# A change to a kernel

A Trainium2 kernel in Tile. Each change is traced through the code before it is run; then its result is given, and at the end why.

## The inputs

From the reference program:

~~~python
D_MODEL = 2048
BATCH = 1
SEQ = 128
DEPTH = 1
DEC_BATCH = 1
DEC_SEQ = 512
PAST_LEN = 128
GRID_W = 64
N_HEADS = 8
QK_NOPE_DIM = 128
ROPE_DIM = 64
V_DIM = 128
KV_RANK = 256
ATTN_W = N_HEADS * V_DIM
CONV_W = D_MODEL - ATTN_W
CONV_K = 3
Q_COLS = N_HEADS * (QK_NOPE_DIM + ROPE_DIM)
IN_COLS = Q_COLS + KV_RANK + ROPE_DIM + 3 * CONV_W
D_FF = -(-8 * D_MODEL // (3 * 256)) * 256
Q_BLOCK = 128
ROPE_THETA = 10000.0
EPS = 1e-6
kernel_name = "hybrid_mla_shortconv_diffusion_step"
_drawn_inputs = setup_inputs
def setup_inputs(seed: int = 0) -> dict:
    key = jax.random.key(seed)
    ks = jax.random.split(key, 24)
    f32 = jnp.float32
    def nrm(k, shape, s=1.0):
        return jax.random.normal(k, shape, f32) * s
    def gain(k, shape):
        return 1.0 + 0.05 * jax.random.normal(k, shape, f32)
    return {
        'x_prompt': nrm(ks[0], (BATCH, SEQ, D_MODEL)),
        'x_sample': nrm(ks[1], (DEC_BATCH, DEC_SEQ, D_MODEL)),
        'cache_ckv': nrm(ks[2], (DEC_BATCH, DEPTH, PAST_LEN, KV_RANK)),
        'cache_krope': nrm(ks[3], (DEC_BATCH, DEPTH, PAST_LEN, ROPE_DIM)),
        'c': nrm(ks[4], (DEC_BATCH, D_MODEL)),
        'c_ctx': nrm(ks[5], (D_MODEL,)),
        'w_ada': nrm(ks[6], (DEPTH, D_MODEL, 6 * D_MODEL), 0.5 * D_MODEL ** -0.5),
        'b_ada': nrm(ks[7], (DEPTH, 6 * D_MODEL), 0.02),
        'g_norm1': gain(ks[8], (DEPTH, D_MODEL)),
        'w_in': nrm(ks[9], (DEPTH, D_MODEL, IN_COLS), D_MODEL ** -0.5),
        'g_kv': gain(ks[10], (DEPTH, KV_RANK)),
        'w_uk': nrm(ks[11], (DEPTH, KV_RANK, N_HEADS, QK_NOPE_DIM), KV_RANK ** -0.5),
        'w_uv': nrm(ks[12], (DEPTH, KV_RANK, N_HEADS, V_DIM), KV_RANK ** -0.5),
        'w_conv': nrm(ks[13], (DEPTH, CONV_K, CONV_W), CONV_K ** -0.5),
        'g_attn_out': gain(ks[14], (DEPTH, ATTN_W)),
        'g_conv_out': gain(ks[15], (DEPTH, CONV_W)),
        'w_out': nrm(ks[16], (DEPTH, D_MODEL, D_MODEL), D_MODEL ** -0.5),
        'g_norm2': gain(ks[17], (DEPTH, D_MODEL)),
        'w_gate_up': nrm(ks[18], (DEPTH, D_MODEL, 2 * D_FF), D_MODEL ** -0.5),
        'w_down': nrm(ks[19], (DEPTH, D_FF, D_MODEL), D_FF ** -0.5),
        'g_final': gain(ks[20], (D_MODEL,)),
    }
def setup_inputs(seed=0):
    import zlib
    import numpy as np
    out = dict(_drawn_inputs(seed))
    spreads = {}
    factors = {'cache_krope': 3.351, 'g_attn_out': 5.654, 'g_conv_out': 5.62, 'g_norm2': 4.099}
    for name, (base, spread) in spreads.items():
        noise = np.random.default_rng([zlib.crc32(name.encode()), seed]).standard_normal(out[name].shape)
        drawn = base * np.exp(spread * noise) if base else spread * noise
        out[name] = __import__('jax').numpy.asarray(drawn.astype(out[name].dtype))
    for name, factor in factors.items():
        out[name] = (out[name] * factor).astype(out[name].dtype)
    return out
~~~

## The kernel

This version passes the check below. Parts that the changes do not touch are left out, as marked.

~~~python
from contextlib import ExitStack
import numpy as np
import concourse.bacc as bacc
import concourse.bass as bass
import concourse.tile as tile
from concourse import mybir
from concourse.bass_utils import run_bass_kernel_spmd
F32 = mybir.dt.float32
F32R = mybir.dt.float32r
AF = mybir.ActivationFunctionType
ALU = mybir.AluOpType
AX = mybir.AxisListType
P = 128
D = 2048
KT = D // P
NH = 8
NOPE = 128
ROPE = 64
KVR = 256
CW = 1024
# ... lines 21 to 37 stand in the diff
    n = 0
    for name, w in names:
        _OFF[name] = (n, n + w)
        n += w
    return n
NFIRST = _columns(("bada1", 2 * 32), ("g1", 2 * KT), ("gkv", 2), ("ctx", 2 * P), ("ctxkr", P), ("sel", 4))
NCONST = _columns(("bada2", 2 * 64), ("g2", 2 * KT), ("gattn", 8), ("gconv", 8), ("gfin", KT), ("wconv", 24), ("ident", P))
# ... lines 45 to 65 stand in the diff
        return tagged(name, shape, bufs)
    def psA():
        return psum.tile([P, 2, 512], F32, name="psA", tag="psA", bufs=2)
    def psB():
        return psum.tile([P, 512], F32, name="psB", tag="psB", bufs=4)
    def sam(t):
        return t[:, :, 0:256]
    def pro(t):
        return t[:, :, 256:320]
    def row(t):
        return t[:, :, 0:320]
    def two(ap, n):
        return ap.rearrange("p (j n) -> p j n", j=2)
    PARTS = ((0, sam), (1, pro))
    def last_of(engine):
        return next(i for i in reversed(nc.cur_bb.bb.instructions) if i.engine == engine.engine)
    class after:
        def __init__(self, *ins):
            self.c = [tc.issue_after(i) for i in ins]
        def __enter__(self):
            for c in self.c:
                c.__enter__()
        def __exit__(self, *e):
            for c in self.c:
                c.__exit__(*e)
    def split(hi, lo, src):
        A.copy(hi, src)
        return V.tensor_tensor(lo, src, hi.bitcast(F32), op=ALU.subtract)
    def split_mul(hi, lo, src, s):
# ... lines 95 to 107 stand in the diff
            for j in halves:
                newest[T] = T.matmul(out[:, j, 0:n], w[p], x[q][:, j, 0:n], start=first and i == 0, stop=last and i == 2).ins
    def fetch(dst, src):
        with after(newest[nc.sync]):
            newest[nc.sync] = nc.sync.dma_start(dst, src).ins
    newest = {}
    cc = pool.tile([P, KT, 2], F32, name="cc")
    newest[nc.sync] = nc.sync.dma_start(cc, a["cc"]).ins
    const = pool.tile([P, NCONST], F32, name="const")
    const1 = R(F32, (P, NFIRST))
    def cst(name, *dims):
        lo, hi = _OFF[name]
        ap = (const1 if name in ("bada1", "g1", "gkv", "ctx", "ctxkr", "sel") else const)[:, lo:hi]
        if len(dims) == 2:
            ap = ap.rearrange("p (a b) -> p a b", a=dims[0])
        return ap
    ident = cst("ident")
    bada = cst("bada2", 64, 2)
# ... lines 126 to 129 left out
    sc = pool.tile([P, KT, 2], F32, name="sc")
# ... lines 131 to 135 left out
    mod2 = pool.tile([P, 64, 2], F32, name="mod2")
    def rstd(ssq, width, halves=(0, 1), out=None, wide=False):
# ... lines 138 to 140 left out
        ps = {j: pa[:, j, 0:320] if wide else psB()[:, 0:320] for j in halves}
        for j in halves:
            T.matmul(ps[j], ones, ssq[:, j, :], start=True, stop=True)
        for j in halves:
            A.activation(t[:, j, :], ps[j], AF.Ln, bias=eps, scale=1.0 / width)
            V.tensor_scalar(v[:, j, :], ps[j], 1.0 / width, EPS, op0=ALU.mult, op1=ALU.add)
        hs = slice(halves[0], halves[-1] + 1)
        vv, tt, oo = v[:, hs, :], t[:, hs, :], out[:, hs, :]
        A.activation(oo, tt, AF.Exp, scale=-0.5)
        V.tensor_tensor(tt, oo, oo, op=ALU.mult)
        V.scalar_tensor_tensor(tt, tt, -0.5, vv, op0=ALU.mult, op1=ALU.mult)
        V.scalar_tensor_tensor(oo, tt, 1.5, oo, op0=ALU.add, op1=ALU.mult)
        return out
    def add_sq(acc, t, first, e=G):
        if first:
            A.activation(acc, t, AF.Square)
        else:
            q = T2()
            qv = q if len(t.shape) == 3 else q[:, 0, :]
            A.activation(qv, t, AF.Square)
            e.tensor_tensor(acc, acc, qv, op=ALU.add)
    def ada1(g):
# ... lines 163 to 173 stand in the diff
                for j in range(4):
                    T.matmul(pb[32 * j:32 * j + 32, 0:P], scp[:, 4 * q + 2 * i + j // 2, :],
                             ws[i][:, j // 2, (j % 2) * P:(j % 2 + 1) * P], start=q + i == 0, stop=q + i == 4)
        if g == 0:
            fetch(const1, a["const1"])
        ev = small([P, 256], "ev", 1)
        A.copy(ev[:, 0:P], pb[:, 0:P])
        T.matmul(pb[:, 256:260], ev[:, 0:P], cst("sel"), start=True, stop=True)
        b = cst("bada1").rearrange("p (s k v) -> p k s v", s=2, v=2)[:, g]
# ... lines 183 to 200 stand in the diff
        yield
        with after(newest[T]):
            pb = psB()
            for v in range(2):
                for j in range(4):
                    T.matmul(pb[32 * j:32 * j + 32, v * P:(v + 1) * P], ones[:, 0:32], acc[v][:, j * P:(j + 1) * P],
                             start=True, stop=True)
            ev = small([P, 256], "ev", 1)
            A.copy(ev, pb[:, 0:256])
        yield
        with after(newest[T]):
            for v in range(2):
                T.transpose(pb[:, 256 + v * P:256 + (v + 1) * P], ev[:, v * P:(v + 1) * P], ident)
            col = pb[:, 256:512].rearrange("p (v j x) -> p j v x", v=2, j=4)[:, :, :, 0]
            fs = slice(4 * b, 4 * b + 4)
            V.tensor_tensor(mod2[:, fs, :], col, bada[:, 4 * b:4 * b + 4, :], op=ALU.add)
            if 8 <= b < 12:
                g = cst("g2", KT, 2)[:, 4 * (b - 8):4 * (b - 8) + 4, :]
                V.scalar_tensor_tensor(mod2[:, fs, :], mod2[:, fs, :], 1.0, g, op0=ALU.add, op1=ALU.mult)
    def ada2_steps():
        prev = iter(())
        for b in (0, 1, 2, 3, 4, 8, 5, 9, 6, 10, 7, 11, 12, 13, 14, 15):
            gen = ada2(b)
            for _ in range(16):
                next(gen)
                next(prev, None)
                yield b
            prev = gen
        for _ in prev:
# ... lines 230 to 237 stand in the diff
    def rest_of_background():
        for _ in steps:
            pass
    def modulate(xk, sh, sc_):
        hi, lo = R(F32R, (P, 2, 322)), R(F32R, (P, 2, 322))
        for v, f in PARTS:
            split_mul(f(hi), f(lo), f(xk), sc_[:, v:v + 1])
        split(hi[:, :, 320:322], lo[:, :, 320:322], sh.unsqueeze(2).broadcast_to([P, 2, 2]))
# ... lines 246 to 258 stand in the diff
        o = R() if out is None else None
        for v, f in PARTS:
            A.activation(f(o) if out is None else out[v], f(t), AF.Identity, bias=c2[:, v:v + 1])
        return o
    hs = []
    part = [None] * NEARLY
    ssq = R()
    for k in GROUPS[0]:
        ada1(k)
    for gi, ks in enumerate(GROUPS):
        ws = {}
# ... lines 270 to 288 stand in the diff
            else:
                V.tensor_tensor(part[m], ps[:, :, 0:322], part[m], op=ALU.add)
    r1 = rstd(ssq, D)
    nc.sync.dma_start(const, a["const"])
    cos, sin = R(F32, (P, 2, 256)), R(F32, (P, 2, 256))
    nc.sync.dma_start(cos, a["rope"][0])
    nc.sync.dma_start(sin, a["rope"][1])
    def rope(p):
        o, t = R(), T2(F32, (P, 2, 256))
        V.tensor_tensor(sam(o), sam(p), cos, op=ALU.mult)
        for q in range(4):
            i, o_ = 32 * q, 32 * (q ^ 1)
            V.tensor_tensor(t[o_:o_ + 32], sam(p)[i:i + 32], sin[i:i + 32], op=ALU.mult)
        V.tensor_tensor(sam(o), sam(o), t, op=ALU.add)
# ... lines 303 to 311 stand in the diff
        q = R()
        add_sq(q, ps[0], True)
        add_sq(q, ps[1], False, V)
        rk = rstd(q, KVR)
        ctx = cst("ctx", 2, P)
        for i in range(2):
            n = T1()
            V.scalar_tensor_tensor(n, ps[i], cst("gkv")[:, i:i + 1], rk, op0=ALU.mult, op1=ALU.mult)
            split(ckv_h[i][:, 0:128], ckv_l[i][:, 0:128], ctx[:, i, :])
            split(two(ckv_h[i][:, 128:640], 256), two(ckv_l[i][:, 128:640], 256), sam(n))
            A.copy(two(ckvp[:, i, :], 64), pro(n))
        nc.scalar.dma_start(a["o_ckv"], ckvp)
    def early_kr():
        ko = rope(finish(part[2], r1))
        split(kr_h[:, 0:128], kr_l[:, 0:128], cst("ctxkr"))
        split(two(kr_h[:, 128:640], 256), two(kr_l[:, 128:640], 256), sam(ko))
        for i in range(2):
            G.memset(krp[i], 0.0)
            A.copy(two(krp[i][64 * i:64 * i + 64, :], 64), pro(ko)[64 * i:64 * i + 64])
        nc.scalar.dma_start(a["o_kr"], krp[0][0:64, :])
    def early_qr():
        qr.append(rope(finish(part[3 + len(qr)], r1)))
    def early_qn():
        qn.append(finish(part[7], r1))
# ... lines 336 to 354 stand in the diff
        finish(proj(a["w_rest"][3 * c], hs, n=322), r1, seq(z))
        t, c2 = scaled(proj(a["w_rest"][3 * c + 1], hs, n=322), r1)
        for v, f in PARTS:
            V.scalar_tensor_tensor(seq(z)[v], f(t), c2[:, v:v + 1], seq(z)[v], op0=ALU.add, op1=ALU.mult)
        A.mul(y, z, wcv[:, c, 1:2])
        for lo, hi in ((0, S), (S, 640)):
            V.scalar_tensor_tensor(y[:, lo + 1:hi], z[:, lo:hi - 1], wcv[:, c, 0:1], y[:, lo + 1:hi],
                                   op0=ALU.mult, op1=ALU.add)
            V.scalar_tensor_tensor(y[:, lo:hi - 1], z[:, lo + 1:hi], wcv[:, c, 2:3], y[:, lo:hi - 1],
                                   op0=ALU.mult, op1=ALU.add)
# ... lines 365 to 371 stand in the diff
    for h in range(1, NH):
        qn.append(finish(proj(a["w_rest"][23 + h], hs, n=322), r1))
    del hs
# ... lines 375 to 381 stand in the diff
            for r in range(2):
                mm3(ps, [t[:, r, cs] for t in uk], (two(ckv_h[r], 320), two(ckv_l[r], 320)), r == 0, r == 1)
            kh, kl = R(F32R), R(F32R)
            split(kh, kl, row(ps))
# ... lines 386 to 392 stand in the diff
        for t0 in (0, 2, 4):
            n = min(2, 5 - t0)
            pb = psB()
            pv = pb.rearrange("p (t e d) -> p t e d", t=2, e=2)
            for t in range(t0, t0 + n):
                out = pb[:, (t - t0) * 256:(t - t0 + 1) * 256]
                ts = slice(t * P, (t + 1) * P)
                for r in range(2):
                    T.matmul(out, ckv_h[r][:, ts], uv[0][:, r, :], start=r == 0, stop=False)
                    T.matmul(out, ckv_h[r][:, ts], uv[1][:, r, :], start=False, stop=False)
                    T.matmul(out, ckv_l[r][:, ts], uv[0][:, r, :], start=False, stop=r == 1)
            for e in range(2):
                split(vh[e][:, t0:t0 + n, :], vl[e][:, t0:t0 + n, :], pv[:, 0:n, e, :])
# ... lines 406 to 414 stand in the diff
        pr, e = h // 2, h % 2
        qh, ql, qs = R(F32R, (P, S)), R(F32R, (P, S)), R(F32R, (P, S))
        split_mul(two(qh, 256), two(ql, 256), sam(qn[h]), SCALE)
        a0, b0 = 64 * e, 64 * (1 - e)
        split_mul(two(qs[a0:a0 + 64, :], 256), two(qs[b0:b0 + 64, :], 256), sam(qr[pr])[a0:a0 + 64], SCALE)
        qp = small([P, C], "qnp")
        A.mul(two(qp, 64), pro(qn[h]), SCALE)
        return qh, ql, qs, qp
    anchor = []
    def softmax(s, p):
        nm, sm = small([P, 1], "nm", 4), small([P, 1], "sm", 4)
        i = V.tensor_reduce(nm, s, axis=AX.XY if len(s.shape) == 3 else AX.X, op=ALU.max, negate=True)
        anchor[:] = [A.activation(p, s, AF.Exp, bias=nm, accum_out=sm).ins, i.ins]
        V.reciprocal(sm, sm)
        V.tensor_scalar(p, p, sm, None, op0=ALU.mult)
    attn = []
    assq = R()
    def scores(h, k, q, qrp, j):
        kh, kl, kp = k
        qh, ql, qs, qnp = q
        out = []
        for t in (2 * j, 2 * j + 1):
            ts = slice(t * P, (t + 1) * P)
            ps = psA()
# ... lines 439 to 445 stand in the diff
            pb = psB()
            T.matmul(pb[:, 0:C], qnp, kp, start=True, stop=False)
            T.matmul(pb[:, 0:C], qrp, krp[h % 2], start=False, stop=True)
            p = small([P, C], "pp")
            softmax(pb[:, 0:C], p)
            out.append(p)
        return out
    def values(h, v, j, p):
        vh, vl, vp = v
        if j == 0:
            attn.append(R())
        o = attn[h]
        po = psB()
        for k0 in (0, 2, 4):
            n = min(2, 5 - k0)
            pb = psB()
# ... lines 462 to 468 stand in the diff
                    T.matmul(po[:, 0:256], st[:, k0 + k, :], mv[:, k, :], start=k0 + k == 0 and i == 0,
                             stop=k0 + k == 4 and i == 2)
        A.copy(o[:, j, 0:256], po[:, 0:256])
        if j:
            pb = psB()
            T.transpose(pb[:, 0:C], p[2], ident)
            pt = small([P, C], "pt")
            A.copy(pt, pb[:, 0:C])
            T.matmul(pb[:, 256:256 + C], vp, pt, start=True, stop=True)
            A.copy(pro(o), two(pb[:, 256:256 + C], 64))
            add_sq(assq, o, h == 0)
    def gain(t, g):
        hl = R(F32R), R(F32R)
        split_mul(*hl, t, g)
        return hl
    credit[1] = RATES[1]
    kv = kv_pair(0)
    k = kv[0](0)
    with after(last_of(A), last_of(V)):
# ... lines 488 to 490 left out
    for h in range(NH):
        for j in range(2):
            p = scores(h, k, q, kv[2], j)
            todo.append((h, kv[1][h % 2], j, p))
            if len(todo) > LAG:
                values(*todo.pop(0))
            if h == 6 and j == 0:
                late = list(anchor)
# ... lines 499 to 504 left out
    while todo:
        values(*todo.pop(0))
    def add_gated(ps, r, m):
        t = T1()
        V.tensor_tensor(t, row(ps), r, op=ALU.mult)
        for v, f in PARTS:
            V.scalar_tensor_tensor(f(x1[m]), f(t), mod2[:, m, v:v + 1], f(x1[m]), op0=ALU.mult, op1=ALU.add)
    x1 = []
    credit[1] = RATES[2]
    na = []
# ... lines 515 to 521 stand in the diff
            nc.sync.dma_start(x1[m], a["x"][m])
            add_gated(ps, rc, m)
            if m >= 8:
                with after(last_of(A), last_of(V)):
                    na.append(gain(attn.pop(0), cst("gattn")[:, m - 8:m - 7]))
            if m == 12:
# ... lines 528 to 619 stand in the diff
        col = ps[:, n:n + c]
        for i in range(c):
            T.matmul(col[:, i:i + 1], ssq[:, i * P:(i + 1) * P], ones[:, 0:1], start=True, stop=True)
        A.activation(t, col, AF.Sqrt, bias=eps, scale=1.0 / D)
        V.tensor_scalar(v, col, 1.0 / D, EPS, op0=ALU.mult, op1=ALU.add)
        V.reciprocal(y, t)
        V.tensor_tensor(t, y, y, op=ALU.mult)
        V.scalar_tensor_tensor(t, t, -0.5, v, op0=ALU.mult, op1=ALU.mult)
        V.scalar_tensor_tensor(y, t, 1.5, y, op0=ALU.add, op1=ALU.mult)
        for i in range(c):
# ... lines 630 to 636 stand in the diff
        nc.sync.dma_start(a["o_y"][:, ms[0]:ms[-1] + 1, off:off + n], o)
# ... lines 638 to 644 stand in the diff
                for i, (p, q) in enumerate(((0, 0), (0, 1), (1, 0))):
                    T.matmul(two(pb[:, 0:n], n // 2), ws[m][p][:, kk, :], mids[kk][q][:, :, c0:c1],
                             start=kk + i == 0, stop=kk == CHUNK - 1 and i == 2)
            newest[T] = last_of(T)
            for v, lo, hi in ((0, c0, min(c1, 256)), (1, 256, c1)):
                if lo < hi:
                    xo = x1[m][:, :, lo:hi]
                    V.scalar_tensor_tensor(xo, two(pb[:, 0:n], n // 2)[:, :, lo - c0:hi - c0], mod2[:, 48 + m, v:v + 1], xo,
                                           op0=ALU.mult, op1=ALU.add)
            sq = two(fssq if m == 0 else T2(F32, (P, n)), n // 2)
            A.activation(sq, x1[m][:, :, c0:c1], AF.Square)
            newest[V] = last_of(V)
            if m:
                e = V if m > KT - 3 else G
                e.tensor_tensor(two(fssq, n // 2), two(fssq, n // 2), sq, op=ALU.add)
            if off and m == 2:
                with after(newest[T]):
                    rf = rstd_tokens(last, 384)
            if off and 4 <= m < KT - 2:
                with after(newest[V]):
                    for i in range((m - 4) * KT // 10, (m - 3) * KT // 10):
                        out_y([i], slice(128, 320), 384, 0, rf)
        last = fssq
    rf = rstd_tokens(last, 256)
# ... lines 669 to 675 stand in the diff
    s = np.zeros((P, 4), np.float32)
    for j in range(4):
        for v in range(2):
            s[32 * j + v, 2 * (j % 2) + v] = 1.0
    return s
def _tables():
    rows = S // GRID_W
    row = np.repeat(np.arange(rows, dtype=np.float32), GRID_W)
    col = np.tile(np.arange(GRID_W, dtype=np.float32), rows)
    nf = ROPE // 4
    inv = np.float32(10000.0) ** (-np.arange(nf, dtype=np.float32) / np.float32(nf))
    ang = np.concatenate([row[:, None] * inv, col[:, None] * inv], axis=-1).astype(np.float32)
    cos, sin = np.cos(ang).T, np.sin(ang).T
    return np.ascontiguousarray(np.stack([np.concatenate([cos] * 4), np.concatenate([sin, -sin] * 2)])
                                .reshape(2, P, 2, 256).astype(np.float32))
def _arrays(i):
    i = {k: np.asarray(v) for k, v in i.items()}
    d = {}
    xs, xp = i["x_sample"][0], i["x_prompt"][0]
# ... lines 695 to 705 left out
    ], axis=1))
# ... lines 707 to 709 left out
        np.eye(P, dtype=np.float32),
    ], axis=1))
    d["cc"] = np.ascontiguousarray(np.stack([_feat(i["c"][0]), _feat(i["c_ctx"])], axis=2))
    wa = i["w_ada"][0]
    d["ada1"] = np.ascontiguousarray(wa[:, :2 * D].reshape(4, 4, P, 2, KT, P).transpose(4, 0, 2, 1, 3, 5)
                                     .reshape(KT, 4, P, 4, 256))
    d["ada2"] = np.ascontiguousarray(wa[:, 2 * D:].reshape(8, 2, P, 16, 512).transpose(3, 0, 2, 1, 4))
# ... lines 717 to 720 left out
    heads = w[:, :o1].reshape(D, NH, QK)
    kr = w[:, o2:o3]
    early = np.concatenate([w[:, o1:o2], kr, kr, heads[:, :, NOPE:].reshape(D, -1), heads[:, :NEARLY - 7, :NOPE].reshape(D, -1)], axis=1)
    d["w_early"] = np.ascontiguousarray(early.reshape(KT, P, NEARLY, P))
    bg, cg, u = (w[:, o3 + n * CW:o3 + (n + 1) * CW].reshape(D, 8, P) for n in range(3))
    trip = np.stack([u, cg, bg], axis=2).reshape(D, -1)
    d["w_rest"] = _cols(np.concatenate([trip, heads[:, NEARLY - 7:, :NOPE].reshape(D, -1)], axis=1), 39 - NEARLY)
    uk, uv = i["w_uk"][0].reshape(2, P, 4, 256), i["w_uv"][0].reshape(2, P, 4, 256)
# ... lines 729 to 737 stand in the diff
def kernel(**inputs):
    arrays = _arrays(inputs)
    nc = bacc.Bacc("TRN2", target_bir_lowering=False, num_devices=1, dynamic_dma_scratch_size=1024)
    aps = {n: nc.dram_tensor(n, v.shape, F32, kind="ExternalInput").ap() for n, v in arrays.items()}
    for n, s in _OUTS.items():
        aps[n] = nc.dram_tensor(n, s, F32, kind="ExternalOutput").ap()
    build(nc, aps)
    res = run_bass_kernel_spmd(nc, [arrays], core_ids=[0]).results[0]
    y = res["o_y"].transpose(1, 0, 2).reshape(D, S + C)
    a, b = y[:, :384].reshape(D, 2, 192), y[:, 384:].reshape(D, 2, P)
    ys = np.ascontiguousarray(np.concatenate([b, a[:, :, :P]], axis=2).reshape(D, S).T)[None]
    yp = np.ascontiguousarray(a[:, :, P:].reshape(D, C).T)[None]
    ckv = np.ascontiguousarray(res["o_ckv"].transpose(2, 1, 0).reshape(C, KVR))[None, None]
    kr = np.ascontiguousarray(res["o_kr"].T)[None, None]
    return yp, ys, ckv, kr
~~~

## The check

Each version is built for the chip and then run in the instruction-level simulator with its race detector on. The run must end, and the outputs must be finite and agree with the reference within bounds. A version can fail by a data race, a semaphore race, a deadlock, NaN or inf, wrong values, a read of memory that it has not written, or a refusal by the build. The simulator fills memory that was never written with NaN and refuses most reads of bytes that still belong to an earlier tile. Tile gives a tile its slot at its first write; tiles of one tag take their slots in the order in which the code first writes them, while other ready work may be reordered; a deadlock over slots is found when the kernel is built.

## Change 1, to the kernel above

~~~diff
--- before.py
+++ after.py
@@ -21,17 +21,21 @@
 DFF = 5632
 NMID = DFF // P
 CHUNK = 4
-NCH = NMID // CHUNK
+NU = KT // 4
+ND_U = (NMID - CHUNK) // 4
+WINDOW = KT // 2
 S = 512
 C = 128
 QK = NOPE + ROPE
 SCALE = QK ** -0.5
 EPS = 1e-6
 GRID_W = 64
-NR, NT = 55, 6
+NR, NT, ND = 57, 3, 6
 NEARLY = 8
 GROUPS = [(0,), (1,)] + [(k, k + 1) for k in range(2, KT, 2)]
-RATES = (1.3, 0.0, 1.3, 0.5, 1.0)
+RATES = (1.22, 0.0, 1.22, 0.0, 0.25)
+PRODUCTS = (("p1", 0, "b11", 322), ("p2", 1, "b21", 322), ("p6", 5, "t2", 322), ("p7", 3, "t3", 322),
+            ("p4", 2, "t4", 322), ("p5", 4, "n1", 320), ("p3", 6, "b22", 320))
 LAG = 1
 _OFF = {}
 def _columns(*names):
@@ -45,21 +49,22 @@
 def build(nc, a):
     with tile.TileContext(nc, schedule_with_timeline_sim=True) as tc, ExitStack() as es:
         pool = es.enter_context(tc.tile_pool(name="sb", bufs=1))
-        psum = es.enter_context(tc.tile_pool(name="ps", bufs=1, space=bass.MemoryType.PSUM))
-        _emit(nc, tc, pool, psum, a)
-class _Halves:
-    def __init__(self, t0, t1):
-        self.t = (t0, t1)
-    def __getitem__(self, key):
-        return self.t[key[1]][key[0], key[2]]
-def _emit(nc, tc, pool, psum, a):
+        dram = es.enter_context(tc.tile_pool(name="dr", bufs=1, space=bass.MemoryType.DRAM))
+        _emit(nc, tc, pool, dram, a)
+def _emit(nc, tc, pool, dram, a):
     V, A, T, G = nc.vector, nc.scalar, nc.tensor, nc.gpsimd
+    psums = ExitStack()
+    psum = psums.enter_context(tc.tile_pool(name="ps", bufs=1, space=bass.MemoryType.PSUM, reuse_waits="tile"))
     def R(dtype=F32, shape=(P, 2, 320), name="r"):
         return pool.tile(list(shape), dtype, name=name, tag="R", bufs=NR)
     def T1(dtype=F32, shape=(P, 2, 320), name="t1"):
         return pool.tile(list(shape), dtype, name=name, tag="T1", bufs=NT)
     def T2(dtype=F32, shape=(P, 2, 320), name="t2"):
         return pool.tile(list(shape), dtype, name=name, tag="T2", bufs=NT)
+    def brief(n, name):
+        return pool.tile([P, n], F32, name=name, tag="D", bufs=ND)
+    def dr(name, shape):
+        return dram.tile(list(shape), F32, name=name, tag=name, bufs=1)
     def tagged(tag, shape, bufs, dtype=F32):
         return pool.tile(list(shape), dtype, name=tag, tag=tag, bufs=bufs)
     def small(shape, name, bufs=2):
@@ -95,13 +100,13 @@
         A.mul(hi, src, s)
         V.scalar_tensor_tensor(lo, src, s, hi.bitcast(F32), op0=ALU.mult, op1=ALU.subtract)
     def load(src, shape):
-        raw = tagged("wr", shape, 3)
+        raw = tagged("wr", shape, 2)
         nc.sync.dma_start(raw, src)
         return raw
     def wsplit(raw):
-        hi, lo = tagged("wh", raw.shape, 4, F32R), tagged("wl", raw.shape, 4, F32R)
+        hi, lo = tagged("wh", raw.shape, 2, F32R), tagged("wl", raw.shape, 2, F32R)
         newest[V] = split(hi, lo, raw).ins
-        background()
+        background(2)
         return hi, lo
     def mm3(out, w, x, first, last, n=320, halves=(0, 1)):
         for i, (p, q) in enumerate(((0, 0), (0, 1), (1, 0))):
@@ -163,11 +168,11 @@
         pb = psB()
         for q in range(4):
             if q % 2:
-                ws = [T2(F32, (P, 2, 256)) for _ in range(2)]
+                ws = [R(F32, (P, 2, 256)) for _ in range(2)]
                 for i in range(2):
                     fetch(ws[i], a["ada1"][g, q, :, 2 * i:2 * i + 2])
             else:
-                w = tagged("wr", (P, 4, 256), 3)
+                w = tagged("wr", (P, 4, 256), 2)
                 fetch(w, a["ada1"][g, q])
                 ws = [w[:, 0:2], w[:, 2:4]]
             for i in range(2):
@@ -183,18 +188,19 @@
         V.tensor_tensor(mod1[:, g], two(pb[:, 256:260], 2), b, op=ALU.add)
         V.scalar_tensor_tensor(mod1[:, g, 1], mod1[:, g, 1], 1.0, cst("g1", KT, 2)[:, g, :], op0=ALU.add, op1=ALU.mult)
     def ada2(b):
-        acc = [tagged("acc", (P, 512), 2) for _ in range(2)]
+        acc = [brief(512, "acc") for _ in range(2)]
         for q in range(8):
-            w = tagged("aw", (P, 2, 512), 2)
-            nc.sync.dma_start(w, a["ada2"][b, q])
+            ws = [brief(512, "aw") for _ in range(2)]
+            for kk in range(2):
+                nc.sync.dma_start(ws[kk], a["ada2"][b, q, :, kk])
             for kk in range(2):
                 k = 2 * q + kk
                 with after(newest[V]):
                     for v in range(2):
                         if k == 0:
-                            V.tensor_scalar(acc[v], w[:, kk], sc[:, k, v:v + 1], None, op0=ALU.mult)
+                            V.tensor_scalar(acc[v], ws[kk], sc[:, k, v:v + 1], None, op0=ALU.mult)
                         else:
-                            V.scalar_tensor_tensor(acc[v], w[:, kk], sc[:, k, v:v + 1], acc[v],
+                            V.scalar_tensor_tensor(acc[v], ws[kk], sc[:, k, v:v + 1], acc[v],
                                                    op0=ALU.mult, op1=ALU.add)
                 yield
         yield
@@ -230,8 +236,8 @@
             yield b
     steps = ada2_steps()
     credit = [0.0, 0.0]
-    def background():
-        credit[0] += credit[1]
+    def background(n):
+        credit[0] += n * credit[1]
         while credit[0] >= 1:
             credit[0] -= 1
             next(steps, None)
@@ -246,13 +252,8 @@
         return hi, lo
     def scaled(ps, r, out=None):
         t, c2 = out or T1(), small([P, 2], "c2", 4)
-        if isinstance(ps, _Halves):
-            for j in range(2):
-                V.tensor_tensor(t[:, j, :], ps[:, j, 0:320], r[:, j, :], op=ALU.mult)
-                V.tensor_copy(c2[:, j:j + 1], ps[:, j, 320:321])
-        else:
-            V.tensor_tensor(t, row(ps), r, op=ALU.mult)
-            V.tensor_copy(c2, ps[:, :, 320])
+        V.tensor_tensor(t, row(ps), r, op=ALU.mult)
+        V.tensor_copy(c2, ps[:, :, 320])
         return t, c2
     def finish(ps, r, out=None):
         t, c2 = scaled(ps, r)
@@ -270,19 +271,21 @@
         for k in ks:
             x = T1()
             fetch(x, a["x"][k])
-            raw = tagged("aw", (P, NEARLY, P), 2)
-            fetch(raw, a["w_early"][k])
+            raw = [R(F32, (P, 4, P)) for _ in range(2)]
+            for i in range(2):
+                fetch(raw[i], a["w_early"][k][:, 4 * i:4 * i + 4])
             hs.append(modulate(x, mod1[:, k, 0], mod1[:, k, 1]))
             add_sq(ssq, x, k == 0)
+            ws[k] = [tagged(n, (P, NEARLY, P), 2, F32R) for n in ("wh", "wl")]
             for i in range(2):
-                ws[k, i] = wsplit(raw[:, 4 * i:4 * i + 4, :])
+                newest[V] = split(*(t[:, 4 * i:4 * i + 4, :] for t in ws[k]), raw[i]).ins
         if gi + 1 < len(GROUPS):
             for k in GROUPS[gi + 1]:
                 ada1(k)
         for m in range(NEARLY):
             ps = psA()
             for k in ks:
-                mm3(ps, [t[:, m % 4, :] for t in ws[k, m // 4]], hs[k], k == ks[0], k == ks[-1], 322)
+                mm3(ps, [t[:, m, :] for t in ws[k]], hs[k], k == ks[0], k == ks[-1], 322)
             if gi == 0:
                 part[m] = R(F32, (P, 2, 322))
                 V.tensor_copy(part[m], ps[:, :, 0:322])
@@ -303,9 +306,10 @@
         A.copy(pro(o), pro(p))
         return o
     ckv_h, ckv_l = [R(F32R, (P, 640)) for _ in range(2)], [R(F32R, (P, 640)) for _ in range(2)]
-    ckvp = pool.tile([P, 2, C], F32, name="ckvp")
+    prompt = R(F32, (P, 4, C))
+    ckvp = prompt[:, 0:2, :]
     kr_h, kr_l = R(F32R, (P, 640)), R(F32R, (P, 640))
-    krp = [pool.tile([P, C], F32, name=f"krp{i}") for i in range(2)]
+    krp = [prompt[:, 2 + i, :] for i in range(2)]
     qr, qn = [], []
     def early_ckv():
         ps = [finish(part[i], r1) for i in range(2)]
@@ -336,19 +340,18 @@
     early = [early_ckv, early_kr, early_qr, early_qr, early_qr, early_qr, early_qn]
     def proj(w, xs, pieces=(0, 1), n=320):
         ps = psA()
-        for i in pieces:
-            raw = load(w[i], (P, 8, P))
-            for kk in range(8):
-                if kk % 4 == 0:
-                    ws = wsplit(raw[:, kk:kk + 4, :])
-                mm3(ps, [t[:, kk % 4, :] for t in ws], xs[8 * (i - pieces[0]) + kk], i == pieces[0] and kk == 0,
-                    i == pieces[-1] and kk == 7, n)
+        lo, hi = 8 * pieces[0], 8 * pieces[-1] + 8
+        raw = load(w[:, lo:hi], (P, hi - lo, P))
+        for k in range(hi - lo):
+            if k % 8 == 0:
+                ws = wsplit(raw[:, k:k + 8, :])
+            mm3(ps, [t[:, k % 8, :] for t in ws], xs[k], k == 0, k == hi - lo - 1, n)
         return ps
     def seq(t):
         return two(t[:, 0:S], 256), two(t[:, S:640], 64)
     credit[1] = RATES[0]
     wcv = cst("wconv", 8, 3)
-    conv = []
+    conv = [dr(f"conv{c}", (P, 640)) for c in range(8)]
     cssq = R()
     for c in range(8):
         z, y = T2(F32, (P, 640)), T2(F32, (P, 640))
@@ -365,7 +368,7 @@
         t, c2 = scaled(proj(a["w_rest"][3 * c + 2], hs, n=322), r1, R())
         for v, f in PARTS:
             V.scalar_tensor_tensor(f(t), f(t), c2[:, v:v + 1], seq(y)[v], op0=ALU.add, op1=ALU.mult)
-        conv.append(t)
+        nc.scalar.dma_start(two(conv[c], 320), t)
         if early:
             early.pop(0)()
         add_sq(cssq, t, c == 0)
@@ -375,7 +378,9 @@
     rc = rstd(cssq, CW, out=cssq)
     def kv_pair(pr):
         raw = load(a["w_kv"][pr], (P, 2, 2, 256))
-        uk, uv = wsplit(raw[:, 0]), wsplit(raw[:, 1])
+        both = wsplit(raw)
+        uk, uv = [t[:, 0] for t in both], [t[:, 1] for t in both]
+        pk = R(F32, (P, 5, C))
         def keys(e):
             cs = slice(e * P, (e + 1) * P)
             ps = psA()
@@ -386,7 +391,7 @@
             pb = psB()
             for r in range(2):
                 T.matmul(pb[:, 0:C], raw[:, 0, r, cs], ckvp[:, r, :], start=r == 0, stop=r == 1)
-            kp = small([P, C], "kp")
+            kp = pk[:, e, :]
             A.copy(kp, pb[:, 0:C])
             return kh, kl, kp
         vh, vl = [R(F32R, (P, 5, P)) for _ in range(2)], [R(F32R, (P, 5, P)) for _ in range(2)]
@@ -406,9 +411,9 @@
         pb = psB()
         for r in range(2):
             T.matmul(pb[:, 0:256], ckvp[:, r, :], raw[:, 1, r, :], start=r == 0, stop=r == 1)
-        vp = small([P, 256], "vp")
+        vp = pk[:, 2:4, :].rearrange("p a b -> p (a b)")
         A.copy(vp, pb[:, 0:256])
-        qp = small([P, C], "qrp")
+        qp = pk[:, 4, :]
         A.mul(two(qp, 64), pro(qr[pr]), SCALE)
         return keys, [(vh[e], vl[e], vp[:, e * P:(e + 1) * P]) for e in range(2)], qp
     def q_split(h):
@@ -439,7 +444,7 @@
             for i, (st, mv) in enumerate(((qh, kh), (qh, kl), (ql, kh), (qs, two(kr_h, 320)), (qs, two(kr_l, 320)))):
                 for i2 in range(2):
                     T.matmul(ps[:, i2, 0:320], st[:, ts], mv[:, i2, :], start=i == 0, stop=i == 4)
-            p = T1()
+            p = R()
             softmax(row(ps), p)
             out.append(p.rearrange("p a b -> p (a b)"))
         if j:
@@ -462,7 +467,7 @@
             for k in range(n):
                 for t in range(2):
                     T.transpose(pb[:, k * 256 + t * P:k * 256 + (t + 1) * P], p[t][:, (k0 + k) * P:(k0 + k + 1) * P], ident)
-            ph, pl = T2(F32R, (P, 2, 256)), T2(F32R, (P, 2, 256))
+            ph, pl = T1(F32R, (P, 2, 256)), T2(F32R, (P, 2, 256))
             split(ph[:, 0:n, :], pl[:, 0:n, :], two(pb, 256)[:, 0:n, :])
             for k in range(n):
                 for i, (st, mv) in enumerate(((vh, ph), (vh, pl), (vl, ph))):
@@ -515,7 +520,9 @@
     with after(*late):
         nv = []
         for k in range(8):
-            nv.append(gain(conv.pop(0), cst("gconv")[:, k:k + 1]))
+            t = R()
+            nc.sync.dma_start(t, two(conv[k], 320))
+            nv.append(gain(t, cst("gconv")[:, k:k + 1]))
         for m in range(KT):
             ps = proj(a["w_out"][m], nv, (0,))
             x1.append(R())
@@ -528,92 +535,160 @@
                 with after(newest[T]):
                     ra = rstd(assq, CW, out=assq)
     del nv
+    def splits(xs, n, wide):
+        (b1, b2), e = xs, G if wide else V
+        ta, tb = T1(F32, (P, 2, n)), T2(F32, (P, 2, n))
+        e.tensor_tensor(ta[:, 0], b1[:, 1], b2[:, 1], op=ALU.subtract)
+        e.tensor_tensor(ta[:, 1], b1[:, 1], b1[:, 0], op=ALU.subtract)
+        e.tensor_tensor(tb[:, 0], b2[:, 1], ta[:, 1], op=ALU.subtract)
+        e.tensor_tensor(tb[:, 1], b2[:, 0], tb[:, 0], op=ALU.subtract)
+        out = {}
+        one = R(F32R, (P, 2, n))
+        split(one[:, 0], one[:, 1], b1[:, 0])
+        out["b11"] = one[:, 0], one[:, 1]
+        for t, names in ((b2, ("b21", "b22")), (ta, ("t3", "n1")), (tb, ("t2", "t4"))):
+            hi, lo = R(F32R, (P, 2, n)), R(F32R, (P, 2, n))
+            split(hi, lo, t)
+            for k, name in enumerate(names):
+                out[name] = hi[:, k], lo[:, k]
+        return out
     ssq = R()
-    hs = []
-    ps2, raw2, ws2 = [], [], []
-    def first_two(k):
-        if k == 0:
-            ps2.extend(_Halves(psB(), psB()) for _ in range(2))
-        if k % 8 == 0:
-            raw2[:] = [load(a["w_gu"][m, k // 8], (P, 8, P)) for m in range(2)]
-        if k % 4 == 0:
-            ws2[:] = [wsplit(t[:, k % 8:k % 8 + 4, :]) for t in raw2]
-        for m in range(2):
-            mm3(ps2[m], [w[:, k % 4, :] for w in ws2[m]], hs[k], k == 0, k == KT - 1, 322)
+    hs, us = [], []
+    x1d = [dr(f"x1_{m}", (P, 640)) for m in range(KT)]
     credit[1] = RATES[3]
     for m in range(KT):
         add_gated(proj(a["w_out"][m], na, (1,)), ra, m)
         add_sq(ssq, x1[m], m == 0, G if m < KT - 2 else V)
-        hs.append(modulate(x1[m], mod2[:, 16 + m, :], mod2[:, 32 + m, :]))
-        if m >= 8:
-            first_two(m - 8)
-    for k in range(8, KT):
-        first_two(k)
-    del na
+        u = (T1 if m % 2 else T2)(F32, (P, 2, 322))
+        for v, f in PARTS:
+            A.mul(f(u), f(x1[m]), mod2[:, 32 + m, v:v + 1])
+        G.tensor_copy(u[:, 0, 320:322], mod2[:, 16 + m, :])
+        G.memset(u[:, 1, 320:322], 0.0)
+        nc.scalar.dma_start(two(x1d[m], 320), x1[m])
+        us.append(u)
+        if m % 2:
+            hs.append(splits(us, 322, False))
+            us = []
+    del na, x1
     r2 = rstd(ssq, D, wide=True)
-    def gate(ps, r=None):
-        s = R()
-        if r is None:
-            A.activation(s, row(ps), AF.Silu)
+    psums.close()
+    psum = psums.enter_context(tc.tile_pool(name="ps8", bufs=1, space=bass.MemoryType.PSUM, reuse_waits="tile"))
+    def psB():
+        return psum.tile([P, 512], F32, name="bank", tag="bank", bufs=8)
+    def weights(src):
+        q = tagged("wr", (P, 2, 8, P), 2)
+        nc.sync.dma_start(q[:, :, 0:4, :], src)
+        V.tensor_tensor(q[:, :, 4:6, :], q[:, :, 1:4:2, :], q[:, :, 0:1, :].broadcast_to([P, 2, 2, P]), op=ALU.add)
+        V.tensor_tensor(q[:, :, 6, :], q[:, :, 5, :], q[:, :, 1, :], op=ALU.add)
+        V.tensor_tensor(q[:, :, 7, :], q[:, :, 6, :], q[:, :, 2, :], op=ALU.add)
+        hi, lo = tagged("wh", (P, 2, 7, P), 2, F32R), tagged("wl", (P, 2, 7, P), 2, F32R)
+        newest[V] = split(hi, lo, q[:, :, 1:8, :]).ins
+        background(2)
+        return hi, lo
+    def seven(units):
+        ps = {}
+        for u, (src, xs) in enumerate(units):
+            w = weights(src)
+            for name, i, x, n in PRODUCTS:
+                if u == 0:
+                    ps[name] = psB()
+                n = min(n, xs[0][x][0].shape[-1])
+                for kp in range(2):
+                    for t, (p, q) in enumerate(((0, 0), (0, 1), (1, 0))):
+                        newest[T] = T.matmul(ps[name][:, 0:n], w[p][:, kp, i, :], xs[kp][x][q][:, 0:n],
+                                             start=u + kp + t == 0, stop=u == len(units) - 1 and kp + t == 3).ins
+        return ps
+    mid = [dr(f"mid{i}", (P, 640)) for i in range(NMID)]
+    credit[1] = RATES[4]
+    for i in range(NMID):
+        ps = seven([(a["w_gu"][i, u], hs[2 * u:2 * u + 2]) for u in range(NU)])
+        e0, e1 = T1(F32, (P, 2, 322)), T2(F32, (P, 2, 322))
+        g, up = T1(F32, (P, 2, 322)), T2(F32, (P, 2, 322))
+        t, u2, u3, u4 = e0[:, 0], e0[:, 1], e1[:, 0], e1[:, 1, 0:320]
+        A.copy(t, ps["p1"][:, 0:322])
+        V.tensor_tensor(g[:, 0], ps["p2"][:, 0:322], t, op=ALU.add)
+        V.tensor_tensor(u2, t, ps["p6"][:, 0:322], op=ALU.subtract)
+        V.tensor_tensor(u3, u2, ps["p7"][:, 0:322], op=ALU.subtract)
+        V.tensor_tensor(up[:, 0], ps["p4"][:, 0:322], u3, op=ALU.subtract)
+        V.tensor_tensor(u4, u2[:, 0:320], ps["p5"][:, 0:320], op=ALU.subtract)
+        V.tensor_tensor(up[:, 1, 0:320], ps["p5"][:, 0:320], u3[:, 0:320], op=ALU.subtract)
+        V.tensor_tensor(g[:, 1, 0:320], ps["p3"][:, 0:320], u4, op=ALU.add)
+        G.tensor_tensor(row(g), row(g), r2, op=ALU.mult)
+        G.tensor_tensor(row(up), row(up), r2, op=ALU.mult)
+        for v, f in PARTS:
+            A.activation(f(g), f(g), AF.Silu, bias=g[:, 0, 320 + v:321 + v])
+            V.scalar_tensor_tensor(f(up), f(up), up[:, 0, 320 + v:321 + v], f(g), op0=ALU.add, op1=ALU.mult)
+        nc.scalar.dma_start(two(mid[i], 320), row(up))
+    del hs, r2
+    rest_of_background()
+    y = [[dr(f"y{mp}_{i}", (P, 640)) for i in range(2)] for mp in range(KT // 2)]
+    there = {}
+    visits = 2 * (ND_U - 1) + WINDOW
+    for n in range(visits):
+        mp = n % (KT // 2)
+        first = n < KT // 2
+        if n % 2 == 0 and n // 2 < ND_U:
+            xs = []
+            for k in range(2):
+                bs = T1(), T2()
+                for e in range(2):
+                    nc.sync.dma_start(bs[e], two(mid[4 * (n // 2) + 2 * k + e], 320))
+                xs.append(splits(bs, 320, True))
+            there[n // 2] = xs
+        units = [u for u in there if 2 * u <= n < 2 * u + WINDOW]
+        ps = seven([(a["w_down"][u, n - 2 * u], there[u]) for u in units])
+        for u in units:
+            if n == 2 * u + WINDOW - 1:
+                del there[u]
+        ps = {k: p[:, 0:320] for k, p in ps.items()}
+        ya, yb = T1(), T2()
+        t, u2, u3, u4 = (brief(320, x) for x in ("e0", "e1", "e2", "e3"))
+        A.copy(t, ps["p1"])
+        V.tensor_tensor(u2, t, ps["p6"], op=ALU.subtract)
+        if first:
+            V.tensor_tensor(ya[:, 0], ps["p2"], t, op=ALU.add)
         else:
-            t, c2 = scaled(ps, r)
+            for i, yt in enumerate((ya, yb)):
+                nc.sync.dma_start(yt, two(y[mp][i], 320))
+            G.tensor_tensor(ya[:, 0], ya[:, 0], t, op=ALU.add)
+            V.tensor_tensor(ya[:, 0], ps["p2"], ya[:, 0], op=ALU.add)
+        V.tensor_tensor(u3, u2, ps["p7"], op=ALU.subtract)
+        if first:
+            V.tensor_tensor(yb[:, 0], ps["p4"], u3, op=ALU.subtract)
+            V.tensor_tensor(yb[:, 1], ps["p5"], u3, op=ALU.subtract)
+            V.tensor_tensor(u4, u2, ps["p5"], op=ALU.subtract)
+            V.tensor_tensor(ya[:, 1], ps["p3"], u4, op=ALU.add)
+        else:
+            G.tensor_tensor(yb, yb, u3.unsqueeze(1).broadcast_to([P, 2, 320]), op=ALU.subtract)
+            V.tensor_tensor(u4, u2, ps["p5"], op=ALU.subtract)
+            V.tensor_tensor(yb[:, 0], ps["p4"], yb[:, 0], op=ALU.add)
+            V.tensor_tensor(yb[:, 1], ps["p5"], yb[:, 1], op=ALU.add)
+            G.tensor_tensor(ya[:, 1], ya[:, 1], u4, op=ALU.add)
+            V.tensor_tensor(ya[:, 1], ps["p3"], ya[:, 1], op=ALU.add)
+        for i, yt in enumerate((ya, yb)):
+            nc.scalar.dma_start(two(y[mp][i], 320), yt)
+    x1 = [None] * KT
+    for n in range(visits - KT // 2, visits):
+        for i in range(2):
+            m = 2 * (n % (KT // 2)) + i
+            x1[m], t = R(), (T1 if i else T2)()
+            nc.sync.dma_start(x1[m], two(x1d[m], 320))
+            nc.sync.dma_start(t, two(y[m // 2][i], 320))
             for v, f in PARTS:
-                A.activation(f(s), f(t), AF.Silu, bias=c2[:, v:v + 1])
-        return s
-    def up(s, ps, r=None):
-        if r is None:
-            V.tensor_tensor(s, row(ps), s, op=ALU.mult)
-        else:
-            t, c2 = scaled(ps, r)
-            for v, f in PARTS:
-                V.scalar_tensor_tensor(f(s), f(t), c2[:, v:v + 1], f(s), op0=ALU.add, op1=ALU.mult)
-        hl = T1(F32R), T2(F32R)
-        split(*hl, s)
-        return hl
-    credit[1] = RATES[4]
-    mids = [up(gate(ps2[0], r2), ps2[1], r2)]
-    del ps2
-    def mid(m, r=None):
-        n = 320 if r is None else 322
-        s = gate(proj(a["w_gu"][2 * m], hs, n=n), r)
-        return up(s, proj(a["w_gu"][2 * m + 1], hs, n=n), r)
-    def add_down(ps, m):
-        for v, f in PARTS:
-            V.scalar_tensor_tensor(f(x1[m]), f(ps), mod2[:, 48 + m, v:v + 1], f(x1[m]), op0=ALU.mult, op1=ALU.add)
-    def down(c, mids, mps):
-        for mp in mps:
-            raw = load(a["w_down"][c, mp], (P, 2, CHUNK, P))
-            for e in range(2):
-                ps = psA()
-                ws = wsplit(raw[:, e])
-                for kk in range(CHUNK):
-                    mm3(ps, [t[:, kk, :] for t in ws], mids[kk], kk == 0, kk == CHUNK - 1)
-                add_down(ps, 2 * mp + e)
-    mids += [mid(i, r2) for i in range(1, CHUNK)]
-    prev, mids = mids, [mid(CHUNK, r2)]
-    rest_of_background()
-    for mp in range(8):
-        for k in (2 * mp, 2 * mp + 1):
-            xr, h = T1(), T2()
-            V.tensor_tensor(xr, x1[k], r2, op=ALU.mult)
-            for v, f in PARTS:
-                A.activation(f(h), f(xr), AF.Identity, bias=mod2[:, 16 + k, v:v + 1], scale=mod2[:, 32 + k, v:v + 1])
-            hs[k] = R(F32R), R(F32R)
-            split(*hs[k], h)
-        down(0, prev, (mp,))
-    for c in range(1, NCH):
-        if c > 1:
-            mids = [mid(CHUNK * c)]
-            down(c - 1, prev, range(8))
-        mids += [mid(CHUNK * c + i) for i in range(1, CHUNK)]
-        prev = mids
+                V.scalar_tensor_tensor(f(x1[m]), f(t), mod2[:, 48 + m, v:v + 1], f(x1[m]), op0=ALU.mult, op1=ALU.add)
+    mids = []
+    for i in range(CHUNK):
+        t = (T1 if i % 2 else T2)()
+        nc.sync.dma_start(t, two(mid[NMID - CHUNK + i], 320))
+        mids.append((R(F32R), R(F32R)))
+        split(*mids[i], t)
     ws = []
     for mp in range(8):
-        raw = load(a["w_down"][NCH - 1, mp], (P, 2, CHUNK, P))
+        raw = tagged("wr", (P, 2, CHUNK, P), 2)
+        nc.sync.dma_start(raw, a["w_tail"][mp])
         for e in range(2):
-            hl = [t.rearrange("p a b -> p (a b)")[:, 0:512].rearrange("p (k m) -> p k m", m=P) for t in hs[2 * mp + e]]
-            split(*hl, raw[:, e])
-            ws.append(hl)
+            ws.append((R(F32R, (P, CHUNK, P)), R(F32R, (P, CHUNK, P))))
+            split(*ws[-1], raw[:, e])
     def rstd_tokens(ssq, n):
         ps, c = psB(), n // P
         v, t, y = (small([P, 3], s)[:, 0:c] for s in ("rv", "rt", "ry"))
@@ -630,7 +705,7 @@
             T.matmul(ps[:, i * P:(i + 1) * P], y[:, i:i + 1].broadcast_to([P, P]), ident, start=True, stop=True)
         return ps[:, 0:n]
     def out_y(ms, cs, n, off, rf):
-        o = R(F32, (P, len(ms), n), "o")
+        o = brief(len(ms) * n, "o").rearrange("p (m n) -> p m n", m=len(ms))
         for i, m in enumerate(ms):
             V.scalar_tensor_tensor(two(o[:, i], n // 2), x1[m][:, :, cs], cst("gfin")[:, m:m + 1], two(rf, n // 2),
                                    op0=ALU.mult, op1=ALU.mult)
@@ -638,7 +713,7 @@
     rf = None
     for c0, c1, off in ((128, 320, 0), (0, 128, 384)):
         n = 2 * (c1 - c0)
-        fssq = R(F32, (P, n))
+        fssq = brief(n, "fssq")
         for m in range(KT):
             pb = psB()
             for kk in range(CHUNK):
@@ -669,7 +744,9 @@
     for ms in ([0], [1], [2, 3], [4, 5], [6, 7], [8, 9], [10, 11], [12, 13], [14], [15]):
         out_y(ms, slice(0, 128), 256, 384, rf)
 def _cols(w, m):
-    return np.ascontiguousarray(w.reshape(2, 8, P, m, P).transpose(3, 0, 2, 1, 4))
+    return np.ascontiguousarray(w.reshape(KT, P, m, P).transpose(2, 1, 0, 3))
+def _blocks(w):
+    return np.stack([w[..., 0, 1, :], w[..., 0, 0, :], w[..., 1, 0, :], w[..., 1, 1, :]], axis=-2)
 def _feat(v):
     return v.reshape(-1, P).T
 def _select():
@@ -729,9 +806,13 @@
     d["w_kv"] = np.ascontiguousarray(np.stack([uk, uv]).transpose(3, 2, 0, 1, 4))
     wo = i["w_out"][0]
     d["w_out"] = _cols(np.concatenate([wo[CW:], wo[:CW]]), KT)
-    gu = i["w_gate_up"][0].reshape(D, 2, NMID, P).transpose(0, 2, 1, 3).reshape(D, -1)
-    d["w_gu"] = _cols(gu, 2 * NMID)
-    d["w_down"] = np.ascontiguousarray(i["w_down"][0].reshape(NCH, CHUNK, P, 8, 2, P).transpose(0, 3, 2, 4, 1, 5))
+    gu = i["w_gate_up"][0].reshape(NU, 2, 2, P, 2, NMID, P).transpose(5, 0, 3, 1, 2, 4, 6)
+    d["w_gu"] = np.ascontiguousarray(_blocks(gu))
+    wd = i["w_down"][0]
+    dn = wd[:ND_U * 4 * P].reshape(ND_U, 2, 2, P, KT // 2, 2, P).transpose(0, 4, 3, 1, 2, 5, 6)
+    order = (2 * np.arange(ND_U)[:, None] + np.arange(WINDOW)) % (KT // 2)
+    d["w_down"] = np.ascontiguousarray(_blocks(dn[np.arange(ND_U)[:, None], order]))
+    d["w_tail"] = np.ascontiguousarray(wd[ND_U * 4 * P:].reshape(CHUNK, P, 8, 2, P).transpose(2, 1, 3, 0, 4))
     d["rope"] = _tables()
     return d
 _OUTS = {"o_y": (P, KT, S + C), "o_ckv": (P, 2, C), "o_kr": (ROPE, C)}
~~~

### Trace

1. Hunks in order.
   - Constants: `NR` 55 to 57, `NT` 6 to 3, `ND` = 6, `RATES = (1.22, 0.0, 1.22, 0.0, 0.25)`, table `PRODUCTS`.
   - Pools: a DRAM pool, PSUM in `psums`, helpers `brief` (tag D) and `dr`.
   - `load`/`wsplit`: `wr` 2 slots, `wh`/`wl` 2 slots, `background(2)`.
   - `ada1`/`ada2`: R and D tiles in place of T2, `aw` and `acc`.
   - Early projection: raw halves in R, whole `wh`/`wl` tiles.
   - `proj`: one load, a split per 8 k-tiles. Conv outputs go to DRAM.
   - Attention: `prompt` and `pk` hold the small prompt tiles; `p` in R, `ph` in T1.
   - Second `w_out` pass: `u`, `splits`, `x1d`; `psums.close()`, then 8 one-bank PSUM slots.
   - FFN: `weights`, `seven`, `mid`, `y`, the reload of `x1`, the tail; `_cols`, `_blocks`, `w_gu`, `w_down`, `w_tail`.

2. Does SBUF still fit? Take R, T1 and T2 slots as 2592 B (2576 padded to 32).
   - Before: 55*2592 = 142560; T1+T2 12*2592 = 31104; `wr` 12288; `wh`+`wl` 16384; `aw` 8192; `acc` 4096; `ckvp` 1024; `krp` 1024; `kp` 1024; `vp` 2048; `qrp` 1024. Sum 220768.
   - After: 57*2592 = 147744; 6*2592 = 15552; D 6*2048 = 12288; `wr` 2*8192 = 16384; `wh`+`wl` 4*7168 = 28672. Sum 220640.
   - The new total is 128 B below the old one, so space closes. PSUM is 4+4 banks, then 8 banks.

3. Is the seven-product scheme right? `_blocks` gives q0=A01, q1=A00, q2=A10, q3=A11 (first index the k-tile, second the output tile). Then q4=A00+A01, q5=A11+A01, q6=q5+A00, q7=q6+A10.
   - With `t3`=b1'-b2', `n1`=b1'-b1, `t2`=b2'-n1, `t4`=b2-t2 (prime is half 1), `up[:, 0]` = p4-(p1-p6-p7) = A11(b2-t2)-A00 b1+(A11+A01+A00)t2+(A00+A01)t3.
   - Since t2+t3=b1, this is A11 b2 + A01 b1, as wanted. `g[:, 0]` = A00 b1 + A10 b2.
   - Columns 320 and 321 carry the shift in half 0 and zeros in half 1, so the bias comes from `g[:, 0, 320+v]` and `up[:, 0, 320+v]`. The algebra holds.

4. Down phase. `ND_U` = 10, `visits` = 26. Unit u is live for n = 2u..2u+7. At n=8 unit 0 is already deleted (n=7) when unit 4 is made, so 4 units * 14 = 56 R tiles are live. `y[mp]` is written at n=0..7 before its first read at n=8. At n=25 only unit 9 is live and `n - 2 * u` = 7. Indices stay in range.

5. Do R slots deadlock in the second `w_out` pass? `splits` makes 7 R tiles per pair, and `na` holds 16 until `proj` for m=15.
   - At m=9: 35 + 16 + x1[10..15] 6 + `ra` + `ssq` = 59, above 57. Independent work for m=10 and 11 may proceed and releases two `x1` tiles, giving 57.
   - At m=11: 42 + 16 + 2 = 60 even with every `x1` gone, so that pair waits for `na`. Held meanwhile: T1 by u11 and ta11, T2 by tb11. m=12 and m=13 still pass, u12 in T2 and u13 in T1. `add_gated` for m=14 then lacks a T1 slot while ps14 sits in one psA slot. ps15 takes the other psA slot, and its matmuls need only `wr`, `wh`, `wl` and `na`. `na` is then released and the chain opens. It is tight, and rests on other ready work being reordered, but no cycle is shown.

6. Does an `ada2` bank straddle `psums.close()`? `pb` is open only from a block's 19th `next` to its 20th, that is after 3 steps of the following block. This needs the step count, which also decides who has written `mod2`.

7. Background counts. One block takes 16 steps; its tail (the 17th, 18th, 19th and 20th `next`) runs in the first four steps of the next block. The order is 0,1,2,3,4,8,5,9,6,10,7,11,12..., so block 11 sits at index 11. Its `mod2[:, 44:48]` is written at step 12*16+4 = 196.
   - First phase, rate 1.22: 24 conv `proj` + 7 head `proj` = 31, each with two `wsplit` calls of `background(2)`. 62*2.44 = 151.28.
   - Attention: `RATES[1]` is 0.0; `kv_pair` adds nothing.
   - First `w_out` pass, rate 1.22: 16 `proj` with pieces (0,), lo=0, hi=8, one `wsplit` each. 16*2.44 = 39.04.
   - Total 190.32, so 190 steps run. Second pass: `RATES[3]` is 0.0, no step.
   - For comparison, the old rates gave 124*1.3 + 32*1.3 = 202.8 before that pass, past 196. The new total stops 6 short.

8. State at 190 steps: 190 = 11*16 + 14. The tail of index 10 (b=7) was done at step 180. Block 11 has run k=0..13 only, so no `pb` is open at the close and step 6's question ends harmlessly. Its final `V.tensor_tensor(mod2[:, fs, :], col, ...)` for fs = 44..47 has not been emitted.

9. Who reads those columns? `A.mul(f(u), f(x1[m]), mod2[:, 32 + m, v:v + 1])`.
   - m=0 reads column 32 (b=8, index 5, step 100): written.
   - m=11 reads column 43 (b=10, index 9, step 164): written.
   - m=12 reads column 44: written by nobody yet. m=13, 14 and 15 read 45..47 likewise.
   - The shift columns 16+m up to 31 come from b=4..7, finished at step 180: written.

10. Could another call supply six steps? Printed callers are `wsplit`, `weights` and `rest_of_background()`. The last two come after this pass, with `RATES[4]` = 0.25. The early loop now calls `split` directly. Lines 499 to 504 in the attention loop are left out; a `wsplit` there would run at rate 0.0. Tile orders accesses by the code's order, so the later block-11 write becomes a write after the read and cannot feed it.

11. Consequence. `mod2` has its own slot (`name="mod2"`, bufs 1), so no earlier tile's bytes lie there; columns 44..47 hold the fill value NaN. At m=12 the ScalarE multiply takes its scale from this unwritten memory; were that read let through, `u` would become NaN, `splits` would carry it into hs[6], and `seven` would sum it into every gate and up product. All of `o_y` would follow.

12. Remaining places. The DRAM round trips (`conv`, `x1d`, `mid`, `y`) use DRAM tiles with one tag each, written by the scalar queue and read by the sync queue. The Trainium skill says only a completion wait orders such DMAs, and Tile tracks these tiles. GpSimd operands in the FFN (`g`, `up`, `ya`, `yb`, `t`, `u3`, `u4` among them) are all SBUF, as the skill's PSUM page requires.

13. Weighing. The slot squeeze of step 5 is possible but opens if other ready work is reordered. The missing block-11 result is certain on every schedule, since it is fixed by the emission count 190 < 196. The forecast is NaN, first arising at the m=12 scale in the second `w_out` pass.

Verdict before the run: it produces NaN or inf (chance of passing: 6 in 100).

### Result

The version was refused by the build.

~~~text
ValueError: Not enough space for pool "sb" with 222.90625 kb per partition, max_allocated=0 in MemoryType.SB. There was 222.8740234375 kb per partition left
  Pool allocated at kernel.py:51
  line 825, in kernel: build(nc, aps)
  line 50, in build: with tile.TileContext(nc, schedule_with_timeline_sim=True) as tc, ExitStack() as es:
~~~

## Trying a fix

Pool "sb" asks for 222.90625 kb, 228256 B; 222.8740234375 kb, 228223 B, is left: 33 B over. Step 2 charged 2592 B to old T1 and T2 slots, but their printed tiles held 640 words, 2560 B: 30720 B for twelve. The new `u = (T1 if m % 2 else T2)(F32, (P, 2, 322))`, like the FFN's T1 and T2 tiles, makes six slots 2592 B. So the printed tags grow from 220384 to 220640 B, by 256. A repair must free 64 B in 32 B units. R has no slot to spare; `pt` has two 512 B slots, yet each lives only from its copy to its matmul inside `values`, so one suffices. Steps 7 to 9 hold too: 190 steps miss block 11's write at 196, so the rates return to 1.3.

~~~diff
--- before.py
+++ after.py
@@ -34,5 +34,5 @@
 NEARLY = 8
 GROUPS = [(0,), (1,)] + [(k, k + 1) for k in range(2, KT, 2)]
-RATES = (1.22, 0.0, 1.22, 0.0, 0.25)
+RATES = (1.3, 0.0, 1.3, 0.0, 0.25)
 PRODUCTS = (("p1", 0, "b11", 322), ("p2", 1, "b21", 322), ("p6", 5, "t2", 322), ("p7", 3, "t3", 322),
             ("p4", 2, "t4", 322), ("p5", 4, "n1", 320), ("p3", 6, "b22", 320))
@@ -478,5 +478,5 @@
             pb = psB()
             T.transpose(pb[:, 0:C], p[2], ident)
-            pt = small([P, C], "pt")
+            pt = small([P, C], "pt", 1)
             A.copy(pt, pb[:, 0:C])
             T.matmul(pb[:, 256:256 + C], vp, pt, start=True, stop=True)
~~~

One `pt` slot less brings the pool to 227744 B, 479 below the limit. The rates give 161.2 + 41.6 = 202.8, past 196, and 202 lies inside block 12 with no bank open at `psums.close()`. During attention the D slots stand full at six, but nothing there takes D. The main risk is the R, T1 and T2 squeeze of the second `w_out` pass, which opens only once the last `proj` frees `na`; a pass is somewhat likelier than not. Chance of passing: 66 in 100.

The patched version was refused by the build.

~~~text
FailWithoutRetryException: tile pool 'ps8' is still open when its TileContext ends; release it before the context ends (for a tc.tile(), call free() on the tile)
  line 825, in kernel: build(nc, aps)
  line 50, in build: with tile.TileContext(nc, schedule_with_timeline_sim=True) as tc, ExitStack() as es:
~~~

### A second try, on top of the first

The space fault is gone: the build now emits the whole kernel and stops at the end of the `TileContext`, at a second fault that the first hid. The first cause and patch are not contradicted. `_emit` makes its own `psums = ExitStack()`. It enters "ps", closes it with `psums.close()` after `r2`, then enters 'ps8' on the same stack, and nothing closes that stack again. Pools "sb" and "dr" are on `es`, which leaves before the context; `psums` is on neither `with`, so 'ps8' is still open there. The change set this off by moving PSUM from `es` to `psums`. A repair can close `psums` after the last use of a bank, which is the last `out_y` reading `rf`. One `psums.close()` after that loop keeps the swap to eight banks.

~~~diff
--- before.py
+++ after.py
@@ -744,4 +744,5 @@
     for ms in ([0], [1], [2, 3], [4, 5], [6, 7], [8, 9], [10, 11], [12, 13], [14], [15]):
         out_y(ms, slice(0, 128), 256, 384, rf)
+    psums.close()
 def _cols(w, m):
     return np.ascontiguousarray(w.reshape(KT, P, m, P).transpose(2, 1, 0, 3))
~~~

The closing call stands outside the loop, behind every bank user, so 'ps8' ends before its context, while "sb" and "dr" still leave with `es`. What was hidden is the scheduling at the context's end. The second `w_out` pass outruns 57 R slots in program order and needs proj 14 and 15 to use both psA slots before `na` is freed. That squeeze, and the untried numerics of the seven products, remain the risks. Chance of passing: 66 in 100.

The patched version passed the check.

The pass confirms the freed 512 bytes and the closed pool together. No run tested the rate alone, and the patched version was not run on a chip. The patch cures both refusals and gives up the second `pt` slot, an overlap of one prompt block's copy with another's matmul. "the D slots stand full at six" is false: step 161 already uses the first `aw` tile, so five stay held.

## Why change 1 failed

The deciding rule is Tile's: tiles of one tag share slots sized to the largest, padded in SBUF to 32 bytes, and the whole pool must fit the partition. Before the change 223 spare bytes protected these lines; it added 256. The second rule is from the second message: a PSUM tile pool, as 'ps8' is, must be released before its `TileContext` ends. Before, `es` released the PSUM pool. The repair keeps eight banks and closes them after their last user.

On a chip. The build refuses this version, so no program exists and nothing reaches a chip.

The trace in hindsight. Step 2 went wrong. It took "R, T1 and T2 slots as 2592 B" on both sides; among the printed tiles only R held a 322-wide one before. The step closed on being below the old total and never summed the pool against a limit, though it is within 1 KiB of full. The printed `T1()`, `T1(F32R)` and `T2(F32, (P, 640))` of the old code show the 2560.

Steps 7 to 9 recount correctly on the printed callers: 190 steps fall short of 196, so `mod2[:, 44:48]` would be read unwritten. The refusal masked that fault, and no run showed it; the patched version reaches 202. Step 13 ranked it first, although a refused build comes earlier. Step 6 looked at `psums.close()`, but no step asked who closes the second pool; the second run was refused for it. The squeeze of step 5 did not stop the patched version.

To carry over. When a change puts a wider tile under an existing tag in a nearly full pool, take each tag's largest padded tile separately before and after, and sum the whole pool in bytes against the limit.
